# A change to a kernel

A Trainium2 kernel in raw Bass. Each change is traced through the code before it is run; then its result is given, and at the end why.

## The inputs

From the reference program:

~~~python
D_MODEL = 1024
BATCH = 1
SEQ = 256
DEPTH = 1
CHUNK = 64
D_POOL = D_MODEL // 2
POOL_WINDOWS = (2, 4, 8, 16)
POOL_GROUPS = len(POOL_WINDOWS)
POOL_GROUP_DIM = D_POOL // POOL_GROUPS
D_CONV = D_MODEL // 2
CONV_WIDTH = 3
D_IN = D_POOL + 3 * D_CONV + 2 * D_MODEL
N_KEYS = 128
N_EXPERTS = N_KEYS * N_KEYS
PEER_HEADS = 8
PEER_QUERY_DIM = 256
PEER_HALF = PEER_QUERY_DIM // 2
PEER_TOPK = 16
PEER_TOKEN_BLOCK = 128
RMS_EPS = 1e-6
DEPTH_2 = 2
N_A_LAYERS = DEPTH_2 // 2
N_B_LAYERS = DEPTH_2 - N_A_LAYERS
MEM_LEN = 256
MEM_HEADS = 4
MEM_HEAD_DIM = 64
MEM_W = MEM_HEADS * MEM_HEAD_DIM
MIX_W = D_MODEL
MAIN_W = MIX_W - MEM_W
GLA_HEADS = 4
GLA_DV = MAIN_W // GLA_HEADS
GLA_DK = GLA_DV // 2
GLA_RANK = 16
GLA_GATE_NORM = 16.0
GLA_CHUNK = 16
NSA_HEADS = 12
NSA_GROUPS = 4
NSA_HEAD_DIM = MAIN_W // NSA_HEADS
NSA_REP = NSA_HEADS // NSA_GROUPS
CMP_BLOCK = 32
CMP_STRIDE = 16
CMP_HIDDEN = 128
SEL_BLOCK = 64
SEL_TOPK = 16
WINDOW = 512
Q_BLOCK = 64
REL_BUCKETS = 32
def setup_inputs(seed=0):
    out = dict(first_inputs(seed))
    for name, value in second_inputs(seed + 1).items():
        if name != "x":
            out[name + "_2"] = value
    return out
def setup_inputs(seed=0):
    import zlib
    import numpy as np
    out = dict(_drawn_inputs(seed))
    spreads = {}
    factors = {'pool_scale': 3.101,
     'norm_mix_2': 5.157,
     'norm_mem_2': 8.0,
     'norm_ffn_2': 4.96,
     'conv_b_2': 8.0,
     'gla_b_gate_2': 8.0,
     'gla_out_norm_2': 8.0,
     'kv_norm_2': 8.0,
     'cmp_pos_2': 20.031,
     'cmp_b1_2': 200.0,
     'cmp_b2_2': 200.0,
     'final_norm_2': 22.917,
     'rel_bias_2': 3.903}
    for name, (base, spread) in spreads.items():
        noise = np.random.default_rng([zlib.crc32(name.encode()), seed]).standard_normal(out[name].shape)
        drawn = base * np.exp(spread * noise) if base else spread * noise
        out[name] = jnp.asarray(drawn.astype(out[name].dtype))
    for name, factor in factors.items():
        out[name] = (out[name] * factor).astype(out[name].dtype)
    return out
~~~

## The kernel

This version passes the check below. Parts that the changes do not touch are left out, as marked.

~~~python
import concourse.bass as bass
from concourse import mybir
from contextlib import ExitStack
S = 256
D = 1024
KT = D // 128
TT = S // 128
HEADS, TOPK, NKEYS = 8, 16, 128
UNITS = TT * HEADS
NBUF = 8
DEEP = 4
PAIRS = TOPK // 2
RING = 4
SLOT = 24 * 128
FT = 2816 // 128
PLAIN = 3
SEVEN = FT - PLAIN
GH, DK, DV = 4, 96, 192
LEVELS = 9
NC = (S - 32) // 16 + 1
# ... lines 21 to 28 stand in the diff
for _name, _c, _w in STREAM:
    SLOT0[_name] = _n
    _n += _c
GROUPS = [("mean_x", 1, DVE_), ("wina", 4, ACT_), ("mean_mem", 1, DVE_), ("bias", 2, ACT_), ("poolmap", 2, ACT_), ("mix", 8, DVE_),
          ("wout", 4, DVE_), ("mean_ffn", 1, DVE_), ("wqa", 1, DVE_), ("scores_a", 1, ACT_), ("woutb", 3, DVE_),
          ("wqb", 1, ACT_), ("scores_b", 1, ACT_), ("woutc", 1, DVE_), ("wqc", 1, ACT_), ("mean_ffn1", 1, DVE_), ("scores_c", 1, ACT_),
          ("wq3", 1, ACT_), ("scores_3", 1, ACT_), ("wq4", 1, ACT_), ("wqb1", 1, ACT_), ("scores_4", 1, ACT_),
          ("wq5", 1, ACT_), ("wqc1", 1, ACT_), ("scores_5", 1, ACT_), ("wq6", 1, ACT_), ("wqa1", 1, ACT_), ("scores_6", 1, ACT_),
# ... lines 37 to 46 stand in the diff
          ("wout1", 4, DVE_), ("mean_f1", 1, DVE_), ("ffn1", PLAIN, DVE_), ("mean_out", 1, DVE_)]
GROUP0, TAKER, TAKEN = {}, [], []
for _name, _c, _e in GROUPS:
    GROUP0[_name] = len(TAKER)
# ... lines 51 to 88 left out
CST = {}
_n = 0
for _name, _w in [("g_mix", 8), ("ident", 128), ("mean_d", 128), ("mean_dv", 128), ("iota", 16), ("seen", 2), ("flips", 6 * NC), ("own", 6)]:
    CST[_name] = _n
    _n += _w
CST_W = _n
class Steps:
    def __init__(self, eng, sem):
        self.eng, self.sem, self.n, self.at = eng, sem, 0, None
# ... lines 98 to 100 left out
    def join(self):
        self.eng.wait_ge(self.sem, self.n if self.at is None else self.at + (self.n - self.n0))
    def body(self, i, first, each):
        self.n0, self.each = self.n, each
        self.at = (i - first) * each + self.n
# ... lines 106 to 108 left out
        self.at = None
def program(nc, a, out):
# ... lines 111 to 114 left out
    with ctx:
        def sb(name, shape, dt=f32):
            return ctx.enter_context(nc.sbuf_tensor(name, shape, dt))
        def sem(name):
            return ctx.enter_context(nc.semaphore(name))
        wring = sb("wring", [128, RING, SLOT])
        xT = sb("xT", [128, KT, S])
        hT = sb("hT", [128, KT, S])
        cst = sb("cst", [128, CST_W])
# ... lines 124 to 127 left out
        eps = sb("eps", [128, 1])
        rstd = sb("rstd", [128, S])
# ... lines 130 to 133 left out
        def phase(at=0):
            free["at"] = at
        def take(*shape, rows=128):
            n = 1
            for d in shape:
                n *= d
            o = free["at"]
            free["at"] += n
            assert free["at"] <= AW, free["at"]
            v = arena[0:rows, o:o + n]
            if len(shape) == 2:
                v = v.rearrange("p (a b) -> p a b", b=shape[1])
            if len(shape) == 3:
                v = v.rearrange("p (a b c) -> p a b c", b=shape[1], c=shape[2])
            if len(shape) == 4:
                v = v.rearrange("p (a b c d) -> p a b c d", b=shape[1], c=shape[2], d=shape[3])
            return v
        def C(name, w, rows=128):
            return cst[0:rows, CST[name]:CST[name] + w]
        def P(name, i=0, w=1, rows=128):
            return prm[0:rows, PRM[name] + i:PRM[name] + i + w]
# ... lines 155 to 206 left out
        peer_o = arena[:, 0:TT * D].rearrange("p (a b) -> p a b", b=D)
        xgm = arena[:, 2048:4096].rearrange("p (k t) -> p k t", t=S)
        sq_both, sq_fin = memn
        phase()
# ... lines 211 to 217 stand in the diff
        reset = take(2, GH * S, rows=DK)
        xg = take(GH, S, rows=DK)
        ge = take(GH, S, rows=DK)
        cs = [take(GH, S, rows=DK) for _ in range(2)]
        dec = [take(GH, S, rows=DK) for _ in range(3)]
        qe = [take(GH, S, rows=DK) for _ in range(2)]
# ... lines 224 to 237 stand in the diff
        xgF = take(KT, S)
        phase()
# ... lines 240 to 256 left out
        kvc = take(4, S)
# ... lines 258 to 289 left out
        bank = [ctx.enter_context(nc.psum_tensor(f"bank{b}", [128, 512], f32)) for b in range(4)]
        wide = ctx.enter_context(nc.psum_tensor("wide", [128, 4, 512], f32))
# ... lines 292 to 298 left out
        w_full = [sem(f"w_full{r}") for r in range(RING)]
        d_full = [sem(f"d_full{r}") for r in range(RING)]
        group_full = sem("group_full")
        freed = {ACT_: sem("freed_by_act"), DVE_: sem("freed_by_dve")}
# ... lines 303 to 305 left out
        rooted = sem("rooted")
# ... lines 307 to 315 left out
        g_full = [sem(f"g_full{b}") for b in range(NBUF)]
        dots, gelu, wts, diags, v_used = sem("dots"), sem("gelu"), sem("wts"), sem("diags"), sem("v_used")
# ... lines 318 to 323 stand in the diff
        a_s, a_m, a_e, a_p, a_t, a_c, a_o, a_done = [sem(n) for n in (
            "att_scores", "att_max", "att_exp", "att_probs", "att_turned", "att_probsT", "att_sum", "att_out")]
# ... lines 326 to 349 left out
        def _(sp):
            sp.dma_start(cst[:, 0:8], a["cst"][:, 0:8]).then_inc(g_mix_in, 16)
# ... lines 352 to 355 left out
            for name, slots, width in STREAM:
                n0 = SLOT0[name]
                def load(slot, s, more=0):
# ... lines 359 to 365 left out
                    sp.dma_start(wring[:, (n0 + s) % RING, 0:width], a[name][slot]).then_inc(w_full[(n0 + s) % RING], 16)
                if name in ("ffn0", "ffn1"):
                    layer = int(name == "ffn1")
                    def load_up(s):
# ... lines 370 to 372 left out
                        sp.dma_start(wring[:, r, 0:2048], a[name][s][:, 0:2048]).then_inc(w_full[r], 16)
                    def load_down(s):
                        if s >= RING:
                            sp.wait_ge(f_down, layer * (FT - 1) + s - RING + 1)
                        elif layer:
                            sp.wait_ge(f_sum, 4)
                        else:
                            sp.wait_ge(group_full, USED[n0 + s - RING][1])
                        r = (n0 + s) % RING
                        sp.dma_start(wring[:, r, 2048:SLOT], a[name][s][:, 2048:SLOT]).then_inc(d_full[r], 16)
# ... lines 383 to 391 left out
                if name == "win":
                    for s in range(RING):
                        if s:
                            load(s, s)
                        if s == 0:
                            sp.dma_start(cst[:, 8:], a["cst"][:, 8:]).then_inc(loaded, 16)
# ... lines 398 to 401 left out
                    for r in range(2):
                        sp.dma_start(wring[:, r, 2048:SLOT], a["keys"][:, r]).then_inc(ends_in, 16)
                    for r in range(2):
                        sp.dma_start(wring[:, 2 + r, 2048:SLOT], a["wqa"][:, r]).then_inc(ends_in, 16)
# ... lines 406 to 415 left out
            for n in range(4):
                sp.wait_ge(normed, 8 * 10 + 2 * n + 2)
                sp.dma_start(out[:, 2 * n:2 * n + 2, :], hT[:, 2 * n:2 * n + 2, :]).then_inc(stored, 16)
            sp.wait_ge(stored, 64)
        @block.gpsimd
        def _(pool):
# ... lines 422 to 440 left out
            def weight_sums(layer, n):
# ... lines 442 to 446 left out
                pool.wait_ge(w_full[r % RING], 16 * (r // RING + 1))
# ... lines 448 to 456 left out
            def hidden_sums(layer, norms):
                b11, b12, b21, b22 = [hT[:, 4 * kh:4 * kh + 4, 128 * t:128 * t + 128] for kh in range(2) for t in range(2)]
                t1, t2, t3, t4 = [hsum[:, q] for q in range(4)]
                pool.wait_ge(normed, norms)
# ... lines 461 to 472 left out
            rows = a["rows"].tensor
# ... lines 474 to 561 left out
        def _(act):
            steps = Steps(act, sact)
            def copy(o, i, scale=1.0, func=ACT.Copy, bias=None):
                kw = {"bias": bias} if bias is not None else {}
                return nc.scalar.activation(o, i, func, scale=scale, **kw)
            def full(stage, i=0):
                act.wait_ge(group_full, GROUP0[stage] + i + 1)
                return bank[(GROUP0[stage] + i) % 4]
            def halves(b, rows=128):
                return b[0:rows, :].rearrange("p (a t) -> p a t", a=2)
# ... lines 572 to 575 left out
            def root(stage, i=0, rows=128, n=S):
                b = full(stage, i)[0:rows, 0:n]
                copy(b, b, func=ACT.Sqrt, bias=eps[0:rows]).then_inc(rooted, 1)
# ... lines 579 to 626 left out
            def queries(h, b):
                copy(qTa[:, 2 * h:2 * h + 2, :], halves(b)).then_inc(freed[ACT_], 1)
# ... lines 629 to 638 left out
            def memory(i):
                dst = memv[:, i // 2] if i % 2 else memk[:, i // 2]
                copy(dst, halves(full("memkv", i))).then_inc(freed[ACT_], 1)
            def both(t, k):
                return copy(sq_both[:, k, 128 * t:128 * t + 128], xT[:, k, 128 * t:128 * t + 128], func=ACT.Square,
                            scale=fin[:, 1, k:k + 1])
# ... lines 645 to 673 left out
            def keep_head(stage, h):
                copy(scores.rearrange("p (t h) n -> p t h n", t=TT)[:, :, h, :], halves(full(stage))).then_inc(freed[ACT_], 1)
# ... lines 676 to 684 left out
            for u in range(UNITS):
                k = u % DEEP
                for p in range(PAIRS):
                    n = u * PAIRS + p
                    if n == UNITS * PAIRS - 1:
                        for e in range(2):
# ... lines 691 to 694 left out
                            copy(diag[:, n % 4, e, :], ident, scale=wv[:, k, 2 * p + e:2 * p + e + 1]).then_inc(diags, 1)
# ... lines 696 to 704 left out
                    if u == HEADS and p == 0:
                        act.wait_ge(v_used, HEADS * TOPK)
                        copy(peer_o[:, 0, 0:512], wide[:, 2, :]).then_inc(peer_out, 1)
# ... lines 708 to 711 left out
            copy(peer_o[:, 1, 0:512], wide[:, 2, :]).then_inc(low_out, 1)
# ... lines 713 to 717 left out
            def expo(J):
# ... lines 719 to 721 left out
                for j in range(2):
                    src = wide[:, J % 2, j * S:(j + 1) * S]
# ... lines 724 to 728 left out
            def turned(J):
# ... lines 730 to 732 left out
                copy(Pt[:, J % 2], wide[:, 2, :].rearrange("p (a b) -> p a b", b=128)).then_inc(a_c, 1)
            def summed(J):
# ... lines 735 to 737 left out
                lo = 64 * (h % 2)
                copy(mo[lo:lo + 64, h // 2, :], wide[lo:lo + 64, 3, 0:S]).then_inc(a_done, 1)
            def decay(n):
# ... lines 741 to 743 left out
                copy(dec[n % 3], dec[n % 3], func=ACT.Exp, scale=-1.0 / 16).then_inc(g_exp, 1)
            def keep_v(i):
# ... lines 746 to 752 stand in the diff
            copy(glr, b[0:16, 0:S]).then_inc(freed[ACT_], 1)
            b = full("gla_qk0")
            act.wait_ge(scaled0, 2)
            copy(gq[:, 0:2, :], halves(b, DK), scale=float(DK) ** -0.5).then_inc(freed[ACT_], 1)
            for h in range(GH):
# ... lines 758 to 763 left out
            root("mean_fin")
            steps.join()
            act.wait_ge(freed[ACT_], TAKEN[GROUP0["gla_gate"] + 1])
            steps(copy(ge, xg, func=ACT.Abs))
            steps.join()
# ... lines 769 to 781 stand in the diff
            expo(1)
            keep_v(1)
# ... lines 784 to 797 left out
            summed(3)
            keep_v(3)
# ... lines 800 to 812 stand in the diff
                def lin(j, k):
                    act.wait_ge(group_full, j + (g0 + 1))
# ... lines 815 to 830 left out
                def silu(j, k):
                    act.wait_ge(f_conv, j + (k0 + 1))
                    copy(fsa[:, k % 2, :], fy[:, k % 2, 0, :], func=ACT.Silu).then_inc(f_silu, 1)
                def keep_product(j):
# ... lines 835 to 838 left out
                    copy(p1s, bank[(g0 + 3) % 4][:, 0:128]).then_inc(kept, 1)
# ... lines 840 to 875 left out
            for i in range(2):
                act.wait_ge(scaled, 4 + i + 1)
                copy(kvc[:, 2 * i:2 * i + 2, :], halves(full("kvc", i))).then_inc(freed[ACT_], 1)
            copy(nmq, halves(full("nsamq")), scale=0.125).then_inc(freed[ACT_], 1)
            copy(ngl, full("nsagl")[:, 0:72].rearrange("p (t g) -> p t g", t=TT), func=ACT.Sigmoid).then_inc(freed[ACT_], 1)
# ... lines 881 to 889 left out
            def queries1(i):
                copy(nq[:, 2 * i:2 * i + 2, :], halves(full(f"nsaq{i}")), scale=0.125).then_inc(freed[ACT_], 1)
            def keep_kv(i):
                copy(ksw[:, i] if i < 2 else vsw[:, i - 2], halves(full(f"kvs{i}"))).then_inc(freed[ACT_], 1)
# ... lines 894 to 900 left out
            def nsa_turned(J):
# ... lines 902 to 905 left out
                copy(nP[:, J % 2, 0:blocks, :], wide[:, 2, 0:blocks * 128].rearrange("p (a b) -> p a b", b=128)).then_inc(n_c, 1)
            def nsa_summed(J):
                m, base, tt = NSA[J]
                lo = 64 * base
# ... lines 910 to 950 left out
        def _(dve):
            steps = Steps(dve, sdve)
            V = nc.vector
            def full(stage, i=0):
                dve.wait_ge(group_full, GROUP0[stage] + i + 1)
                return bank[(GROUP0[stage] + i) % 4]
            def halves(b, rows=128):
                return b[0:rows, :].rearrange("p (a t) -> p a t", a=2)
            def norm(stage, src, outs):
# ... lines 960 to 978 left out
            def scale(stage, i=0):
# ... lines 980 to 1005 left out
            src = zp[0]
            for g in range(4):
# ... lines 1008 to 1013 left out
                src = dst
# ... lines 1015 to 1124 left out
            def join():
                steps.join()
                dve.sem_inc(fence["dve"])
            def select(u, step):
                k = u % DEEP
                t, h = divmod(u, HEADS)
                src = [scores[:, u, p * NKEYS:(p + 1) * NKEYS] for p in range(2)]
# ... lines 1132 to 1189 left out
            def weigh(u):
                k = u % DEEP
                for r in range(TOPK):
# ... lines 1193 to 1195 left out
                    V.tensor_tensor_reduce(out=G[:, n % NBUF, 0:D], in0=G[:, n % NBUF, 0:D],
                                           in1=wide[:, 0:2, :].rearrange("p a b -> p (a b)"),
                                           scale=1.0, scalar=0.0, op0=ALU.mult, op1=ALU.add,
# ... lines 1199 to 1231 left out
            def keep_sum(t):
                dve.wait_ge(v_used, HEADS * TOPK * (t + 1))
                V.tensor_copy(peer_o[:, t, 512:1024], wide[:, 3, :]).then_inc(peer_out, 1)
            def add_back(n, b):
# ... lines 1236 to 1239 left out
                if n < 2:
                    dve.drain().then_inc(freed[DVE_], 1)
# ... lines 1242 to 1261 left out
            for n in range(2, 4):
                dve.wait_ge(turned_back, n - 1)
                add_back(n, wide[:, n - 2, :])
                gain0(n)
            inverse("mean_mix0")
            b = full("gla_lr")
# ... lines 1268 to 1273 stand in the diff
            dve.wait_ge(late, 32)
            steps(V.scalar_tensor_tensor(out=xg, in0=xg, scalar=0.0, in1=ge, op0=ALU.min, op1=ALU.subtract))
            steps.join()
# ... lines 1277 to 1287 stand in the diff
            def keep_pairs(level):
                for t in range(TT if level < LEVELS - 1 else 1):
                    bv = full(f"gla_p{level}", t)[:].rearrange("p (h q) -> p h q", h=GH)
                    if level == 0:
                        ins = V.tensor_tensor(pairs[:, t], bv, ident.unsqueeze(1).broadcast_to([128, GH, 128]), ALU.mult)
                    elif level == LEVELS - 1:
                        ins = V.tensor_copy(pairs[:, 2], bv)
                    else:
                        dve.wait_ge(freed[DVE_], TAKEN[GROUP0[f"gla_p{level - 1}"] + t])
                        ins = V.copy_predicated(pairs[:, t], lvmask[:, level - 1, :].bitcast(u32).unsqueeze(1).broadcast_to(
                            [128, GH, 128]), bv)
                    ins.then_inc(freed[DVE_], 1)
            def maxi(J):
# ... lines 1301 to 1303 left out
                src = wide[:, J % 2, :].rearrange("p (a s) -> p a s", a=2)
# ... lines 1305 to 1307 left out
                V.tensor_reduce(m[:, J % 2, :], src, X, ALU.max, negate=True).then_inc(a_m, 1)
# ... lines 1309 to 1339 left out
            for n in range(6, LEVELS - 1):
                decayed(n)
# ... lines 1342 to 1365 stand in the diff
            finish(hT, xT, P("norm_ffn", 0, 8))
            scale("ffn0", 1)
            def ffn(stage, layer):
                g0, k0 = GROUP0[stage], layer * FT
                d0 = TAKEN[g0] - 1
                wcol = PRM["ffn_w"] + layer * 132
                def tap(j, k, tap_, c):
# ... lines 1373 to 1379 left out
                    src = bank[(g0 + k) % 4][:, c * S:c * S + S - sh] if plain else fu[:, k % 2, c, 0:S - sh]
                    return V.scalar_tensor_tensor(out=fy[:, k % 2, c, sh:S], in0=src, scalar=w_,
                                                  in1=fy[:, k % 2, c, sh:S], op0=ALU.mult, op1=ALU.add)
                def hidden(j, k):
                    dve.wait_ge(f_silu, j + (k0 + 1))
                    if not isinstance(j, int) or j >= 2:
                        dve.wait_ge(f_down, j + (layer * (FT - 1) - 1))
# ... lines 1387 to 1391 left out
                def tile(j):
                    far_taps(j, j)
                    steps.join()
                    tap(j, j, 1, 0).then_inc(f_conv, 1)
                    tap(j, j, 1, 1).then_inc(freed[DVE_], 1)
                    dve.wait_ge(freed[DVE_], j + (d0 + 1))
                    hidden(j, j)
                def seven(j, k, before=None):
                    n, m0 = j - PLAIN, layer * SEVEN
                    b1, b2, b3, b4 = [bank[(g0 + q) % 4] for q in (3, 0, 1, 2)]
                    def join(o, product_, own, i, after=0):
                        dve.wait_ge(prod, n * 7 + (7 * m0 + product_))
                        if after:
                            dve.wait_ge(joined, n * 7 + (7 * m0 + after))
                        V.tensor_tensor(o, own, i, ALU.add).then_inc(joined, 1)
# ... lines 1407 to 1436 left out
                tap(FT - 1, FT - 1, 1, 0).then_inc(f_conv, 1)
# ... lines 1438 to 1456 left out
            dve.wait_ge(freed[ACT_], TAKEN[GROUP0["nsagl"]])
# ... lines 1458 to 1465 left out
            V.tensor_tensor(hb, b[:, 0:136].rearrange("p (k n) -> p k n", k=2)[:, :, 16], P("cmp_b1", 0, 2), ALU.add).then_inc(c_b, 1)
# ... lines 1467 to 1470 left out
            for base in range(2):
                lo = 64 * base
# ... lines 1473 to 1475 left out
            V.tensor_tensor(v90, b[0:6 * NC, 64:192].rearrange("p (g d) -> p g d", g=2),
                            P("cmp_b2v", 0, 64, rows=6 * NC).unsqueeze(1).broadcast_to([6 * NC, 2, 64]), ALU.add)\
                .then_inc(freed[DVE_], 1)
            dve.wait_ge(freed[DVE_], TAKEN[GROUP0["cmp_out"]])
# ... lines 1480 to 1489 left out
            V.tensor_tensor(cE, sv, cm.unsqueeze(2).broadcast_to([128, 24, NC]), ALU.add).then_inc(c_e, 1)
            dve.drain().then_inc(freed[DVE_], 1)
# ... lines 1492 to 1501 left out
            V.tensor_tensor(cE, cE, cr.unsqueeze(2).broadcast_to([128, 24, NC]), ALU.mult).then_inc(c_p, 1)
# ... lines 1503 to 1545 left out
        def _(pe):
            MM = nc.tensor.matmul
            def begin(stage, i=0):
                g = GROUP0[stage] + i
                if g >= 4:
                    pe.wait_ge(freed[TAKER[g - 4]], TAKEN[g - 4])
                return bank[g % 4]
            def slot(name, i):
                n = SLOT0[name] + i
                pe.wait_ge(w_full[n % RING], 16 * (n // RING + 1))
                return wring[:, n % RING, :]
# ... lines 1557 to 1581 left out
            def project(w, src, b, rows=128, tiles=2, kt=KT, width=None, norms=None):
                width = width or rows
                for m in range(tiles):
                    for k in range(kt):
                        if norms is not None and m == 0:
                            pe.wait_ge(normed, norms + k + 1)
                        ins = MM(b[0:rows, m * S:(m + 1) * S], w[:, (m * kt + k) * width:(m * kt + k) * width + rows],
                                 src[:, k, :], start=k == 0, stop=k == kt - 1)
                return ins
            def done(ins, stage=None):
                ins.then_inc(group_full, 1)
# ... lines 1593 to 1600 left out
            def win_seven(n):
# ... lines 1602 to 1624 left out
                else:
                    pe.wait_ge(freed[DVE_], TAKEN[GROUP0["mean_mem"]])
# ... lines 1627 to 1663 left out
            def tokens(w, src, b, t, ms=(0, 1), norms=None):
                for m in ms:
                    for k in range(KT):
                        if norms and m == 0:
                            pe.wait_ge(normed, norms + k + 1)
# ... lines 1669 to 1704 left out
            def between(u, p):
# ... lines 1706 to 1748 left out
                elif u == UNITS - 1 and p == 0:
                    pe.wait_ge(gained0, 8)
# ... lines 1751 to 1757 stand in the diff
                    ins = nc.tensor.transpose(b[:, k * 128:(k + 1) * 128],
                                              peer_o[:, t, (4 * k4 + k) * 128:(4 * k4 + k + 1) * 128], ident)
# ... lines 1760 to 1766 left out
            def lead(stage, b, w, rows, m, t):
                for k in range(KT):
                    if t and stage == "gla_lr":
                        pe.wait_ge(gained0, 8 + k + 1)
                    ins = MM(b[0:rows, m * S + 128 * t:m * S + 128 * t + 128],
                             w[:, (m * KT + k) * rows:(m * KT + k + 1) * rows], xgm[:, k, 128 * t:128 * t + 128],
                             start=k == 0, stop=k == KT - 1)
                return ins
# ... lines 1775 to 1786 left out
            pe.wait_ge(freed[DVE_], TAKEN[GROUP0["wqa"]])
# ... lines 1788 to 1831 left out
            back(2, wide[:, 0, :]).then_inc(turned_back, 1)
            pe.wait_ge(peer_out, 3)
            back(3, wide[:, 1, :]).then_inc(turned_back, 1)
# ... lines 1835 to 1844 stand in the diff
                b = begin(f"gla_v{i}")
                for k in range(KT):
                    ins = MM(b[:, 0:384], hT[:, k, t * 128:(t + 1) * 128], w[:, k * 384:(k + 1) * 384],
# ... lines 1848 to 1854 stand in the diff
                    pe.wait_ge(g_qk, level)
                kk, qq = (gk, gq) if level == 0 else (ke[(level - 1) % 2], qe[(level - 1) % 2])
# ... lines 1857 to 1863 left out
            def give():
                pe.wait_ge(a_done, JOBS0.stop)
                pe.wait_ge(freed[ACT_], TAKEN[GROUP0["gla_v3"]])
# ... lines 1867 to 1888 stand in the diff
                if J - 2 >= (0 if layer == 0 else JOBS1.start):
                    pe.wait_ge(a_m, J - 1)
                    pe.wait_ge(a_e, J - 1)
                for j in range(2):
                    lo = 64 * (h % 2)
# ... lines 1894 to 1920 left out
            for h in range(GH):
                if h % 2 == 0:
                    b = begin("gla_gate", h // 2)
                ins = MM(b[0:DK, (h % 2) * S:(h % 2 + 1) * S], P("w_gate_up", DK * h, DK, rows=16), glr, start=True, stop=True)
                if h % 2:
                    done(ins)
            b = begin("mean_fin")
            pe.wait_ge(fin_done, 8)
# ... lines 1929 to 1939 stand in the diff
            score(0)
            score(1)
            pair(2)
            gla_v(1)
# ... lines 1944 to 1961 left out
            gla_g(0)
            give()
# ... lines 1964 to 1982 stand in the diff
                    MM(wide[:, n, :], zero[:, 0:128], zero[:], start=True, stop=False)
                def up(j, mean=None):
                    b = begin(stage, j)
                    w = slot(stage, j)
                    done(raw(w, xgF, b, gains, mean) if j < 2 else project(w, hT, b))
                def up_seven(j, k):
# ... lines 1989 to 2000 left out
                    if isinstance(j, int):
                        pe.wait_ge(w_full[r % RING], 16 * (r // RING + 1))
                    else:
                        pe.wait_ge(w_full[r % RING], up_seven.i * 16 + 16 * (r // RING + 1))
# ... lines 2005 to 2010 left out
                    if not later:
                        pe.wait_ge(h_sums, 4 * layer + 4)
                        pe.wait_ge(freed[DVE_], TAKEN[g0 + 2])
# ... lines 2014 to 2029 left out
                def down(j, k, last=False):
                    pe.wait_ge(f_hid, j + (k0 + 1))
                    pe.wait_ge(d_full[(n0 + k) % RING], down_loads(k) if isinstance(j, int) else up_seven.i * 16 + down_loads(k))
# ... lines 2033 to 2042 left out
                pe.wait_ge(normed, norms)
# ... lines 2044 to 2068 left out
            pe.wait_ge(freed[ACT_], TAKEN[GROUP0["nsamq"]])
# ... lines 2070 to 2093 left out
            def nsa_score(J):
                m, base, tt = NSA[J]
                lo, w = 64 * base, 128 * (tt + 1)
# ... lines 2097 to 2135 left out
            def wout1(n, half):
# ... lines 2137 to 2142 left out
                src = naT[:, k, :] if k < 6 else moT1[:, k - 6, :]
# ... lines 2144 to 2173 left out
            pe.wait_ge(freed[DVE_], TAKEN[GROUP0["cmp_out"]])
# ... lines 2175 to 2213 left out
def pack(w, width=128):
    kt, nt = w.shape[0] // 128, w.shape[1] // width
    t = w.reshape(kt, 128, nt, width).transpose(2, 1, 0, 3).reshape(nt // 2, 2, 128, kt * width)
    return t.transpose(0, 2, 1, 3).reshape(nt // 2, 128, 2 * kt * width)
def moving(w):
    return w.reshape(w.shape[0] // 128, 128, -1).transpose(1, 0, 2).reshape(1, 128, -1)
def layout(i):
    import numpy as np
    f = np.float32
    cat = np.concatenate
    col = lambda v: v.reshape(-1, 128).T
    L = {}
# ... lines 2226 to 2231 left out
    wq = pack(i["w_q"][0])
    L["wqa"], L["wq"] = wq[0].reshape(128, 2, 1024), wq[[1, 2, 5, 6, 7]]
    L["wq3"], L["wq4"] = wq[3].reshape(128, 2, 1024), wq[4].reshape(128, 2, 1024)
    L["keys"] = i["sub_keys"][0].transpose(3, 0, 1, 2).reshape(128, 2, 1024)
# ... lines 2236 to 2251 stand in the diff
        L[f"ffn{l}"] = cat([ab, down.reshape(FT, 128, D)], 2)
    kv = i["w_kv_shared_2"].reshape(D, 6, 256)
    L["kvc"] = cat([pack(kv[:, n]) for n in (0, 1)])
    L["kvs"] = cat([pack(kv[:, n]) for n in (2, 4)] + [moving(kv[:, n]) for n in (3, 5)])
# ... lines 2256 to 2267 left out
    def put(name, v):
        p[0:v.shape[0], PRM[name]:PRM[name] + v.shape[1]] = v
# ... lines 2270 to 2274 left out
    put("kv_norm", col(i["kv_norm_2"]))
    put("final_norm", col(i["final_norm_2"]))
    put("pool_scale", col(i["pool_scale"][0]))
    put("conv_w", i["conv_w"][0].reshape(3, 4, 128).transpose(2, 1, 0).reshape(128, 12))
# ... lines 2279 to 2285 stand in the diff
    put("group_w", i["pool_group_w"][0].transpose(1, 0, 2).reshape(128, 512))
    put("cmp_w2k", np.tile(i["cmp_w2_2"][0], (1, 2)))
    put("cmp_w2v", i["cmp_w2_2"][1])
    put("w_gate_up", i["gla_w_gate_up_2"][0])
# ... lines 2290 to 2305 left out
    L["invcnt"] = np.tile(np.stack([1.0 / np.minimum(t + 1, w) for w in (2, 4, 8, 16)]).astype(f)[None], (128, 1, 1))
    L["reset"] = np.tile(np.stack([np.arange(GH * S) % n != 0 for n in (16, S)]).astype(f)[None], (DK, 1, 1))
# ... lines 2308 to 2319 left out
def kernel(**inputs):
# ... lines 2321 to 2327 left out
    a["rows"] = nc.dram_tensor("rows_dram", (12, 896), f32, kind="Internal").ap()
# ... lines 2329 to 2334 left out
~~~

## The check

Each version is built for the chip and then run in the instruction-level simulator with its race detector on. The run must end, and the outputs must be finite and agree with the reference within bounds. A version can fail by a data race, a semaphore race, a deadlock, NaN or inf, wrong values, a read of memory that it has not written, or a refusal by the build. The simulator fills memory that was never written with NaN and refuses most reads of bytes that still belong to an earlier tile.

## Change 1, to the kernel above

~~~diff
--- before.py
+++ after.py
@@ -21,8 +21,8 @@
 EPS = 1e-6
 ACT_, DVE_ = "act", "dve"
 STREAM = [("win", 16, 2048), ("mix", 4, 2048), ("wout", 4, 2048), ("wq", 5, 2048),
-          ("memkv", 4, 2048), ("glalr", 1, 128), ("glaqk", 4, 1536), ("glamq", 1, 2048), ("glav", 2, 3072), ("glag", 4, 1536),
-          ("wout0", 4, 2560), ("ffn0", FT, 3072), ("kvc", 2, 2048), ("nsamq", 1, 2048), ("nsagl", 1, 288), ("nsaq", 3, 2048), ("kvs", 4, 2048),
+          ("memkv", 4, 2048), ("glalr", 1, 128), ("glaqk", 3, 2048), ("glamq", 1, 2048), ("glav", 2, 3072), ("glag", 3, 2048),
+          ("wout0", 4, 2048), ("ffn0", FT, 3072), ("kvc", 2, 2048), ("nsamq", 1, 2048), ("nsagl", 1, 288), ("nsaq", 3, 2048), ("kvs", 4, 2048),
           ("wout1", 4, 2048), ("ffn1", FT, 3072)]
 SLOT0 = {}
 _n = 0
@@ -37,10 +37,10 @@
           ("wq7", 1, ACT_), ("scores_ab1", 1, ACT_), ("scores_7", 1, ACT_), ("scores_c1", 1, ACT_),
           ("memkv", 4, ACT_),
           ("peer_back", 2, DVE_), ("gla_lr", 1, ACT_), ("mean_mix0", 1, DVE_), ("gla_qk0", 1, ACT_),
-          ("gla_gate", 2, ACT_), ("mean_fin", 1, DVE_), ("gla_qk1", 3, ACT_), ("gla_p0", 2, DVE_), ("gla_v0", 1, ACT_), ("gla_mq", 1, ACT_), ("gla_p1", 2, DVE_),
+          ("gla_gate", 2, ACT_), ("mean_fin", 1, DVE_), ("gla_qk1", 2, DVE_), ("gla_v0", 1, ACT_), ("gla_p0", 2, DVE_), ("gla_mq", 1, ACT_), ("gla_p1", 2, DVE_),
           ("gla_p2", 2, DVE_), ("gla_v1", 1, ACT_), ("gla_p3", 2, DVE_), ("gla_p4", 2, DVE_), ("gla_v2", 1, ACT_), ("gla_p5", 2, DVE_),
           ("gla_p6", 2, DVE_), ("gla_v3", 1, ACT_), ("gla_p7", 2, DVE_), ("gla_p8", 1, DVE_), ("gla_g0", 1, ACT_), ("gla_g1", 1, ACT_),
-          ("gla_ms", 2, DVE_), ("gla_g2", 1, ACT_), ("gla_g3", 1, ACT_), ("wout0", 4, DVE_),
+          ("gla_ms", 2, ACT_), ("gla_g2", 1, ACT_), ("wout0", 4, DVE_),
           ("mean_f0", 1, DVE_), ("ffn0", PLAIN, DVE_), ("mean_kv", 1, DVE_), ("kvc", 2, ACT_), ("nsamq", 1, ACT_), ("nsagl", 1, ACT_),
           ("cmp_hid", 1, ACT_), ("nsaq0", 1, ACT_), ("cmp_out", 1, DVE_), ("nsaq1", 1, ACT_), ("nsaq2", 1, ACT_),
           ("kvs0", 1, ACT_), ("cmp_s", 1, DVE_), ("kvs1", 1, ACT_), ("kvs2", 1, ACT_), ("cmp_pT", 1, ACT_), ("kvs3", 1, ACT_),
@@ -211,7 +211,8 @@
         sqC = take(KT, S)
         gq = take(GH, S, rows=DK)
         gk = take(GH, S, rows=DK)
-        gg = take(2 * GH, S, rows=DK)
+        gg = take(6, S)
+        moT = take(2, S)
         gmq = take(2, S)
         glr = take(S, rows=16)
         gv = take(TT, GH * DV)
@@ -224,14 +225,13 @@
         ke = [take(GH, S, rows=DK) for _ in range(2)]
         lvmask = take(LEVELS - 2, 128)
         pairs = take(3, GH, 128)
-        rinv = take(GH, S, rows=DK)
-        moT = take(2, S)
+        rinv = take(GH, S)
+        gout = take(6, S)
         attE = take(2, 2, S)
         attP = take(2, 4, 128)
         attm = take(2, 2)
         atts = take(2, 2)
         attr = take(2, 2)
-        gout = sqC[0:DK]
         phase(AW - KT * S)
         sqF = take(KT, S)
         phase(KT * S)
@@ -318,6 +318,7 @@
         peer_out = sem("peer_out")
         v_low, low_out, turned_back = sem("v_low_half"), sem("low_half_out"), sem("turned_back")
         gained0, scaled0, sq_done, fin_done = sem("gained_mix0"), sem("scaled_mix0"), sem("squares_both"), sem("squares_fin")
+        qk_kept = sem("qk_whole_heads_kept")
         onehot_in, bias_dram = sem("onehot_in"), sem("bias_dram")
         g_l, g_cs, g_dif, g_exp, g_qk, g_done, g_sq, g_out = [sem(n) for n in (
             "gate_logs", "gate_sums", "gla_to_middle", "gla_decay", "gla_decayed", "gla_summed", "gla_squared", "gla_out")]
@@ -746,7 +747,7 @@
                 c, t = divmod(i, 2)
                 copy(gv[:, t, 384 * c:384 * c + 384], full(f"gla_v{i}")[:, 0:384]).then_inc(freed[ACT_], 1)
             def keep_g(i):
-                copy(gg[:, 2 * i:2 * i + 2, :], halves(full(f"gla_g{i}"), DK), func=ACT.Silu).then_inc(freed[ACT_], 1)
+                copy(gg[:, 2 * i:2 * i + 2, :], halves(full(f"gla_g{i}")), func=ACT.Silu).then_inc(freed[ACT_], 1)
             b = full("gla_lr")
             act.wait_ge(scaled0, 1)
             act.wait_ge(fin_done, 8)
@@ -769,13 +770,14 @@
             steps(copy(ge, ge, func=ACT.Exp, scale=-1.0))
             steps.join()
             copy(ge, ge, func=ACT.Ln, bias=1.0).then_inc(g_l, 1)
-            copy(gq[:, 2:4, :], halves(full("gla_qk1", 0), DK), scale=float(DK) ** -0.5).then_inc(freed[ACT_], 1)
-            copy(gk[:, 0:2, :], halves(full("gla_qk1", 1), DK)).then_inc(freed[ACT_], 1)
+            b = full("gla_qk1", 0)
+            copy(gq[:, 2, :], b[0:DK, 0:S], scale=float(DK) ** -0.5)
+            copy(gk[:, 0, :], b[0:DK, S:2 * S]).then_inc(qk_kept, 1)
+            copy(gk[:, 1:3, :], halves(full("gla_qk1", 1), DK)).then_inc(qk_kept, 1)
             decay(0)
+            keep_v(0)
             decay(1)
-            copy(gk[:, 2:4, :], halves(full("gla_qk1", 2), DK)).then_inc(freed[ACT_], 1)
             decay(2)
-            keep_v(0)
             copy(gmq, halves(full("gla_mq")), scale=0.125).then_inc(freed[ACT_], 1)
             decay(3)
             expo(0)
@@ -800,13 +802,12 @@
             keep_g(0)
             act.wait_ge(g_done, 1)
             for n in range(2):
-                copy(sqC[0:DK, 4 * n:4 * n + 4, :], wide[0:DK, 2 * n:2 * n + 2, :].rearrange("p a (b t) -> p (a b) t", b=2),
+                copy(sqC[:, 4 * n:4 * n + 4, :], wide[:, 2 * n:2 * n + 2, :].rearrange("p a (b t) -> p (a b) t", b=2),
                      func=ACT.Square).then_inc(g_sq, 1)
             keep_g(1)
             for i in range(2):
-                root("gla_ms", i, DK, 2 * S)
+                copy(rinv.rearrange("p (q i) t -> p i q t", i=2)[:, i], halves(full("gla_ms", i)), func=ACT.Sqrt, bias=eps[:]).then_inc(freed[ACT_], 1)
             keep_g(2)
-            keep_g(3)
             def ffn(stage, layer):
                 steps.join()
                 g0, k0 = GROUP0[stage], layer * FT
@@ -1268,6 +1269,9 @@
             V.tensor_tensor(b[0:16, 0:S], b[0:16, 0:S], rstd[0:16, :], ALU.mult).then_inc(scaled0, 1)
             finish(hT, xT, fin[:, 2, :])
             b = full("gla_qk0")
+            for m in range(2):
+                V.scalar_tensor_tensor(out=gq[32 * m:32 * m + 32, 3, :], in0=b[DK:128, m * S:(m + 1) * S], scalar=float(DK) ** -0.5,
+                                       in1=rstd[DK:128, :], op0=ALU.mult, op1=ALU.mult)
             V.tensor_tensor(halves(b, DK), halves(b, DK), rstd[0:DK, :].unsqueeze(1).broadcast_to([DK, 2, S]), ALU.mult).then_inc(scaled0, 1)
             norm("mean_fin", xT, [(xT, "g_final", 0)])
             dve.wait_ge(g_l, 1)
@@ -1277,11 +1281,19 @@
             for n in range(2):
                 V.tensor_tensor_scan(cs[n].rearrange("p h t -> p (h t)"), reset[:, n, :], xg.rearrange("p h t -> p (h t)"),
                                      0.0, ALU.mult, ALU.add).then_inc(g_cs, 1)
+            b = full("gla_qk1", 0)
+            dve.wait_ge(qk_kept, 1)
+            V.tensor_scalar(gq[64:DK, 3, :], b[DK:128, 0:S], float(DK) ** -0.5, None, ALU.mult)
+            V.tensor_copy(gk[0:32, 3, :], b[DK:128, S:2 * S]).then_inc(freed[DVE_], 1)
+            b = full("gla_qk1", 1)
+            dve.wait_ge(qk_kept, 2)
+            V.tensor_copy(gk[32:64, 3, :], b[DK:128, 0:S])
+            V.tensor_copy(gk[64:DK, 3, :], b[DK:128, S:2 * S]).then_inc(freed[DVE_], 1)
             def decayed(n):
                 if n >= 2:
                     dve.wait_ge(group_full, GROUP0[f"gla_p{n - 1}"] + 2)
                 elif n == 0:
-                    dve.wait_ge(freed[ACT_], TAKEN[GROUP0["gla_qk1"] + 2])
+                    dve.wait_ge(freed[DVE_], TAKEN[GROUP0["gla_qk1"] + 1])
                 dve.wait_ge(g_exp, n + 1)
                 V.tensor_tensor(qe[n % 2], gq, dec[n % 3], ALU.mult)
                 V.tensor_tensor(ke[n % 2], gk, dec[n % 3], ALU.mult).then_inc(g_qk, 1)
@@ -1342,24 +1354,20 @@
                 keep_pairs(n)
             keep_pairs(LEVELS - 1)
             for h in range(GH):
-                b = full("gla_ms", h // 2)
-                if h % 2 == 0:
-                    norm.n += 1
-                    dve.wait_ge(rooted, norm.n)
-                steps(V.reciprocal(rinv[:, h, :], b[0:DK, (h % 2) * S:(h % 2 + 1) * S]))
+                lo = 64 * (h % 2)
+                dve.wait_ge(freed[ACT_], TAKEN[GROUP0["gla_ms"] + h % 2])
+                steps(V.reciprocal(rinv[:, h, :], rinv[:, h, :]))
                 steps.join()
-                steps(V.tensor_tensor(gout[:, 2 * h:2 * h + 2, :], wide[0:DK, h, :].rearrange("p (b t) -> p b t", b=2),
-                                      rinv[:, h, :].unsqueeze(1).broadcast_to([DK, 2, S]), ALU.mult))
-                if h % 2:
-                    dve.drain().then_inc(freed[DVE_], 1)
-            steps.join()
-            for h in range(GH):
-                dve.wait_ge(freed[ACT_], TAKEN[GROUP0[f"gla_g{h}"]])
-                for v in range(2):
-                    j = 2 * h + v
-                    ins = V.scalar_tensor_tensor(out=gout[:, j, :], in0=gout[:, j, :], scalar=P("out_norm", v, rows=DK),
-                                                 in1=gg[:, j, :], op0=ALU.mult, op1=ALU.mult)
-                ins.then_inc(g_out, 1)
+                steps(V.tensor_tensor(gout[:, h, :], wide[:, h, 0:S], rinv[:, h, :], ALU.mult))
+                steps(V.tensor_tensor(gout[lo:lo + 64, 4 + h // 2, :], wide[lo:lo + 64, h, S:2 * S], rinv[lo:lo + 64, h, :], ALU.mult))
+                dve.wait_ge(freed[ACT_], TAKEN[GROUP0[f"gla_g{h // 2}"]])
+                steps.join()
+                V.scalar_tensor_tensor(out=gout[:, h, :], in0=gout[:, h, :], scalar=P("out_norm", 0), in1=gg[:, h, :],
+                                       op0=ALU.mult, op1=ALU.mult).then_inc(g_out, 1)
+            dve.wait_ge(freed[ACT_], TAKEN[GROUP0["gla_g2"]])
+            for j in range(4, 6):
+                V.scalar_tensor_tensor(out=gout[:, j, :], in0=gout[:, j, :], scalar=P("out_norm", 1), in1=gg[:, j, :],
+                                       op0=ALU.mult, op1=ALU.mult).then_inc(g_out, 1)
             add_groups("wout0", xgF, P("norm_ffn", 0, 8))
             inverse("mean_f0")
             scale("ffn0", 0)
@@ -1751,7 +1759,7 @@
                     lead("gla_lr", begin("gla_lr"), slot("glalr", 0), 16, 0, 0)
                 elif u == UNITS - 1 and p in (2, 4):
                     b = begin("gla_qk0") if p == 2 else bank[GROUP0["gla_qk0"] % 4]
-                    lead("gla_qk0", b, slot("glaqk", 0), DK, p // 2 - 1, 0)
+                    lead("gla_qk0", b, slot("glaqk", 0), 128, p // 2 - 1, 0)
             def back(n, b):
                 t, k4 = divmod(n, 2)
                 for k in range(4):
@@ -1835,10 +1843,10 @@
             done(lead("gla_lr", bank[GROUP0["gla_lr"] % 4], slot("glalr", 0), 16, 0, 1))
             done(mean_both(1, bank[GROUP0["mean_mix0"] % 4], 4))
             for m in range(2):
-                ins = lead("gla_qk0", bank[GROUP0["gla_qk0"] % 4], slot("glaqk", 0), DK, m, 1)
+                ins = lead("gla_qk0", bank[GROUP0["gla_qk0"] % 4], slot("glaqk", 0), 128, m, 1)
             done(ins)
             def gla_qk(stage, i, slot_):
-                done(project(slot("glaqk", slot_), hT, begin(stage, i), rows=DK, norms=None if i else 32))
+                done(project(slot("glaqk", slot_), hT, begin(stage, i), norms=None if i else 32))
             def gla_v(i):
                 c, t = divmod(i, 2)
                 w = slot("glav", c)
@@ -1848,7 +1856,7 @@
                              start=k == 0, stop=k == KT - 1)
                 done(ins)
             def gla_g(i):
-                done(project(slot("glag", i), hT, begin(f"gla_g{i}"), rows=DK))
+                done(project(slot("glag", i), hT, begin(f"gla_g{i}")))
             def pair(level):
                 last = level == LEVELS - 1
                 if level:
@@ -1867,22 +1875,24 @@
                 pe.wait_ge(freed[DVE_], TAKEN[GROUP0["gla_p8"]])
                 for h in range(GH):
                     for v in range(2):
-                        cols = slice(h * DV + v * DK, h * DV + (v + 1) * DK)
+                        c0 = 128 * h if v == 0 else 512 + 128 * (h // 2)
+                        cols = slice(c0, c0 + 128)
                         o = v * S
-                        MM(wide[0:DK, h, o:o + 128], gv[:, 0, cols], pairs[:, 0, h, :], start=True, stop=True)
-                        MM(wide[0:DK, h, o + 128:o + 256], gv[:, 1, cols], pairs[:, 1, h, :], start=True, stop=False)
-                        ins = MM(wide[0:DK, h, o + 128:o + 256], gv[:, 0, cols], pairs[:, 2, h, :], start=False, stop=True)
+                        MM(wide[:, h, o:o + 128], gv[:, 0, cols], pairs[:, 0, h, :], start=True, stop=True)
+                        MM(wide[:, h, o + 128:o + 256], gv[:, 1, cols], pairs[:, 1, h, :], start=True, stop=False)
+                        ins = MM(wide[:, h, o + 128:o + 256], gv[:, 0, cols], pairs[:, 2, h, :], start=False, stop=True)
                 ins.then_inc(g_done, 1)
             def mean_squares():
-                for h in range(GH):
-                    pe.wait_ge(g_sq, h // 2 + 1)
-                    if h % 2 == 0:
-                        b = begin("gla_ms", h // 2)
-                    for v in range(2):
-                        ins = MM(b[0:DK, (h % 2) * S:(h % 2 + 1) * S], C("mean_dv", DK, rows=DK), sqC[0:DK, 2 * h + v, :],
-                                 start=v == 0, stop=v == 1)
-                    if h % 2:
-                        done(ins)
+                pe.wait_ge(g_sq, 2)
+                for i in range(2):
+                    b = begin("gla_ms", i)
+                    lo = 64 * i
+                    for q in range(2):
+                        h = 2 * q + i
+                        MM(b[:, q * S:(q + 1) * S], C("mean_dv", 128), sqC[:, 2 * h, :], start=True, stop=False)
+                        ins = MM(b[:, q * S:(q + 1) * S], cst[lo:lo + 64, CST["mean_dv"]:CST["mean_dv"] + 128],
+                                 sqC[lo:lo + 64, 2 * h + 1, :], start=False, stop=True)
+                    done(ins)
             def score(J):
                 layer, kind, h, tt = JOBS[J]
                 _, _, _, _, _, _, mq = job_bufs(layer)
@@ -1929,11 +1939,11 @@
             for k in range(2):
                 ins = MM(b[:, 0:S], C("mean_d", 128), sq_fin[:, k, :], start=k == 0, stop=k == 1)
             done(ins)
-            for i in range(3):
+            for i in range(2):
                 gla_qk("gla_qk1", i, i + 1)
-            pe.wait_ge(freed[ACT_], TAKEN[GROUP0["gla_qk1"] + 2])
+            gla_v(0)
+            pe.wait_ge(freed[DVE_], TAKEN[GROUP0["gla_qk1"] + 1])
             pair(0)
-            gla_v(0)
             done(project(slot("glamq", 0), hT, begin("gla_mq")))
             pair(1)
             pe.wait_ge(freed[ACT_], TAKEN[GROUP0["gla_mq"]])
@@ -1964,19 +1974,27 @@
             gla_g(1)
             mean_squares()
             gla_g(2)
-            gla_g(3)
+            def wout0(i, n):
+                k = (6, 7, 0, 1, 2, 3, 4, 5)[n]
+                if n == 0:
+                    begin("wout0", i)
+                    slot("wout0", i)
+                if k < 6:
+                    pe.wait_ge(g_out, k + 1)
+                b = bank[(GROUP0["wout0"] + i) % 4]
+                w = wring[:, (SLOT0["wout0"] + i) % RING, :]
+                src = gout[:, k, :] if k < 6 else moT[:, k - 6, :]
+                for m in range(2):
+                    o = (m * KT + k) * 128
+                    ins = MM(b[:, m * S:(m + 1) * S], w[:, o:o + 128], src, start=n == 0 and m == 0, stop=n == KT - 1 and m == 1)
+                if n == KT - 1:
+                    done(ins)
+            for n in range(4):
+                for i in range(4):
+                    wout0(i, n)
             for i in range(4):
-                b = begin("wout0", i)
-                w = slot("wout0", i)
-                for m in range(2):
-                    for n, k in enumerate((8, 9, 0, 1, 2, 3, 4, 5, 6, 7)):
-                        if i == 0 and m == 0 and k < 8 and k % 2 == 0:
-                            pe.wait_ge(g_out, k // 2 + 1)
-                        rows = DK if k < 8 else 128
-                        src = gout[:, k, :] if k < 8 else moT[:, k - 8, :]
-                        o = (m * 10 + k) * 128
-                        ins = MM(b[:, m * S:(m + 1) * S], w[0:rows, o:o + 128], src, start=n == 0, stop=n == 9)
-                done(ins)
+                for n in range(4, KT):
+                    wout0(i, n)
             def ffn(stage, layer, norms, gains, mean):
                 g0, n0, k0 = GROUP0[stage], SLOT0[stage], layer * FT
                 for n in range(4):
@@ -2236,16 +2254,17 @@
     mk = i["w_mem_kv_2"]
     L["memkv"] = cat([x for l in range(2) for x in (pack(mk[l][:, 0:256]), moving(mk[l][:, 256:512]))])
     gw = i["gla_w_in_2"][0]
-    L["glaqk"] = pack(gw[:, 0:768], DK)
-    L["glag"] = pack(gw[:, 1536:2304], DK)
+    own = np.arange(GH * DK).reshape(GH, DK)
+    keys = cat([x for h in range(3) for x in (own[h], own[3, 32 * h:32 * h + 32])])
+    vals = np.arange(GH * DV).reshape(GH, DV)
+    vals = cat([vals[:, 0:128].reshape(-1), vals[:, 128:DV].reshape(-1)])
+    L["glaqk"] = pack(cat([gw[:, keys], gw[:, GH * DK + keys]], 1))
+    L["glag"] = pack(gw[:, 1536 + vals])
     L["glamq"] = pack(gw[:, 2320:2576])
     L["glalr"] = moving(gw[:, 2304:2320])
-    L["glav"] = cat([moving(gw[:, 768:1152]), moving(gw[:, 1152:1536])])
+    L["glav"] = cat([moving(gw[:, 768 + vals[0:384]]), moving(gw[:, 768 + vals[384:768]])])
     wo = i["w_out_2"]
-    rows = np.zeros((10, 128, D), f)
-    rows[0:8, 0:DK] = wo[0][0:768].reshape(8, DK, D)
-    rows[8:10] = wo[0][768:].reshape(2, 128, D)
-    L["wout0"] = pack(rows.reshape(1280, D))
+    L["wout0"] = pack(cat([wo[0][vals], wo[0][768:]]))
     for l in range(2):
         up, down = i["w_up_2"][l], i["w_down_2"][l]
         ab = up.reshape(KT, 128, 2, FT, 128).transpose(3, 1, 2, 0, 4).reshape(FT, 128, 2048)
@@ -2279,7 +2298,8 @@
     put("ffn_w", i["conv_w_2"].reshape(2, 3, 2 * FT, 128).transpose(3, 0, 2, 1).reshape(128, -1))
     put("ffn_b", i["conv_b_2"].reshape(2 * 2 * FT, 128).T)
     put("b_gate", i["gla_b_gate_2"][0].reshape(GH, DK).T)
-    put("out_norm", i["gla_out_norm_2"][0].reshape(2, DK).T)
+    g = i["gla_out_norm_2"][0]
+    put("out_norm", np.stack([g[0:128], np.tile(g[128:DV], 2)], 1))
     put("cmp_b1", i["cmp_b1_2"].T)
     put("cmp_b2k", np.tile(i["cmp_b2_2"][0], 2)[:, None])
     put("cmp_b2v", np.tile(i["cmp_b2_2"][1][None], (6 * NC, 1)))
~~~

### Trace

1. Hunks in order.
- STREAM: `glaqk` and `glag` become 3 slots of 2048; `wout0` width 2048.
- GROUPS: `gla_qk1` 2 groups, taker DVE; `gla_v0` before `gla_p0`; `gla_ms` taker ACT; `gla_g3` gone.
- Arena: `gg`, `rinv`, `gout` on 128 rows; `moT` moved; `gout` no longer aliases `sqC`.
- New semaphore `qk_kept`.
- ACT: `keep_g` on 128 rows; copies of `gq[:, 2]`, `gk[:, 0:3]`; `keep_v(0)` earlier; squares on 128 rows; Sqrt into `rinv`.
- DVE: head 3 gathered from PSUM partitions 96:128; new wait in `decayed(0)`; output loop rewritten.
- PE: `lead`, `project`, `give` on 128 rows; `mean_squares`, `wout0` rewritten.
- Host: columns permuted by `keys`, `vals`; `out_norm` rebuilt.

2. Do the q and k columns land correctly? `keys` holds 3 × (96 + 32) = 384 columns, so `pack` yields 6 tiles: slot 0 = q0, q1; slot 1 = q2, k0; slot 2 = k1, k2, each 2·8·128 = 2048 wide. Rows 96:128 carry head 3's pieces. DVE writes `gq[0:32, 3]`, `gq[32:64, 3]` from `gla_qk0`; `gq[64:96, 3]`, `gk[0:32, 3]` from `gla_qk1` 0; `gk[32:64, 3]`, `gk[64:96, 3]` from `gla_qk1` 1. Every row has a writer. `gla_qk0` comes from the raw `xgm`, and its new instruction multiplies by `rstd`; `gla_qk1` comes from `hT` and takes only the scale. Consistent.

3. Operand legality of the added DVE instructions. The `scalar_tensor_tensor` has `in0=b[DK:128]` in PSUM, `in1=rstd[DK:128, :]` in SBUF, both at partition 96, an immediate scalar and one PSUM input. The Trainium skill, "VectorE: DVE Perf Modes", makes the refusal and the hang depend on SBUF inputs starting apart; here there is one SBUF input. Each moves 32 partitions between quadrant starts 96 → 0, 32, 64. In the output loop `wide`, `rinv`, `gout` share `lo`. All fp32. Whether the builder restricts a partition shift is not in the printed lines.

4. Bank `gla_qk0`. The new reads precede the in-place `tensor_tensor(...).then_inc(scaled0, 1)` on DVE's strict FIFO queue and touch partitions 96:128, which that write (0:96) leaves alone. ACT reads after `wait_ge(scaled0, 2)` and then raises `freed[ACT_]`, so PE reuses the bank only after both readers.

5. Banks `gla_qk1`. ACT reads 0:96; the second copy raises `qk_kept` to 1, the next to 2. DVE reads after `qk_kept` ≥ 1 and ≥ 2 and raises `freed[DVE_]` once per group, after `mean_fin`'s release in `norm`, matching GROUPS. One producer, monotone waits. `decayed(0)` and PE's wait before `pair(0)` use `TAKEN[gla_qk1 + 1]`, which follows DVE's six pieces and, through `qk_kept`, ACT's copies. `gq[:, 0:2]` was copied earlier on ACT's FIFO. Covered.

6. A wait cycle here? With mean_fin = M: qk1 = M+1, M+2; v0 = M+3; p0 = M+4, M+5; mq = M+6; p1 = M+7, M+8. `begin(v0)` needs M−1 (gate 1), freed before ACT's own `TAKEN[gla_gate + 1]` wait. `begin(mq)` needs M+2, p1 needs M+3 and M+4. ACT runs copies, `decay(0)`, `keep_v(0)`, `decay(1)`, `decay(2)`, `gmq`. DVE's new block stands after the scans and needs only PE's qk1 groups and ACT's copies, which follow the `g_l` increment. `keep_v(0)` needs v0, which PE issues without any decay. ACT's release order gate, v0, mq agrees with GROUPS. The waits inside `decay` are left out. No cycle in the printed lines.

7. `give`. `gv` is written by `keep_v` as columns 0:384 and 384:768 of `vals`. v = 0 takes `128*h`; v = 1 takes 512 (h = 0, 1) or 640 (h = 2, 3), whose rows 0:64 are the even head's tail and 64:128 the odd head's. The other half is finite surplus. Per bank the triples are sequential: the third matmul adds onto the second with no `start` between. `wide[:, h]` is fully written before the 128-row Square, which puts (h, v) at `sqC[:, 2h+v]`.

8. `mean_squares`. Group i holds h = i and i + 2, `lo = 64*i = 64*(h % 2)`: the real tail rows. Sum over 128 + 64 = 192 = DV; `mean_dv` is 128 wide in CST, its host fill is left out. Is the 64-row matmul a row-tile collision? It writes the bank that the 128-row matmul just wrote. The Trainium skill, "PSUM — Partial Sum Buffer", names as colliding two writes from different row tiles of one tiling mode into one bank × quadrant. Bank i receives only row tile `lo` and full-array matmuls that overlap its rows; tiles 0 and 64 go to different banks. Operand starts agree at `lo`. The q = 1 `start` clears bits after q = 0 has closed.

9. `rinv`. View `(q i)` index [:, i, q] is head 2q + i, matching the halves. ACT raises `freed[ACT_]` in the order g0, g1, ms0, ms1, g2, as in GROUPS. DVE waits `TAKEN[gla_ms + h % 2]`. ACT's reads of `wide` end before `g_sq` = 2, which precedes the ms groups, so DVE's `wide` reads do not meet ACT's. Both `root` calls go with both `norm.n += 1` waits, so `rooted` stays in count. Both DVE releases go with the taker change.

10. Output loop. Each dependent step has `steps.join()` before it. `gout[:, 4]` is written by h = 0 (0:64) and h = 1 (64:128), `gout[:, 5]` by h = 2, 3, all joined inside their trips. `gg` tiles 0–3 come from g0, g1 (`h // 2`), tiles 4, 5 from g2, waited. `out_norm` column 1 is the tail gain tiled twice. `g_out` counts 1..6, tile k ready at k + 1, the value PE waits for.

11. `wout0`. Four groups open four banks and four ring slots (RING = 4). `begin` needs G−4..G−1 = g1, ms0, ms1, g2, all freed by ACT with no wout0 result. The slots follow glav 1 and glag 0–2, consumed before; the `load` waits and USED are left out. In each bank only (n = 0, m = 0) has `start`; (n = 0, m = 1) finds cleared bits on disjoint columns and overwrites, the idiom that the PSUM page of the Trainium skill allows. Rows `wo[0][vals]` match tiles 0–5, `moT` tiles 6, 7; `give` waited on `a_done`. `done` order 0..3.

12. Space, in words: before 2048 + 256 (`gmq` to `rinv` unchanged) with `gg` 2048, `moT` 512; after `gg` 1536, `moT` 512, `gout` 1536: growth 1024 words, 4 KiB. AW is left out, so the total cannot be compared with it. `gout` and attention buffers shift up 1024 words, towards `sqF` at `AW - KT*S`; `sqF`'s writer follows the wout0 groups, which follow all `gout` reads only at group 3. `gout` ends 2054 + words of attention buffers below the phase end, at least 2048, so it lies below `sqF`. `xgF` (2048:4096) covers `gq`, `gk`, dead by then; `moT` starts at 5632.

13. Weighing. No fault follows from the printed lines. Open risks: the 4 KiB growth, slot counts in unprinted lines, partition-shifted copies. The riskiest new release is DVE's of the `gla_qk1` banks, which ACT reads too; `dve.wait_ge(qk_kept, 1)` and `dve.wait_ge(qk_kept, 2)` make it cover ACT's copies. The version should pass.

Verdict before the run: it passes the check (chance of passing: 70 in 100).

### Result

The version passed the check. It also gave the right result on a Trainium2 chip.

## Why change 1 passed

A near version failed with a data race:

~~~text
PsumBankConflict: PSUM bank conflict (core 0): PE WRITE(bank3) and the earlier PE WRITE(bank3) both use PSUM bank 3, partitions 0-31, and nothing orders them: the earlier instruction is PE instruction #1744 and engine PE is only synchronized with PE instructions through #1726. PSUM collision: two Tensor Engine matmuls from different row tiles (stationary operands at SBUF partitions 0 and 64, tiling mode 64x128) write the same PSUM bank quadrant (partitions 0-127 and 0-127) without ordering. The PE array runs different row tiles of one tiling mode concurrently; on trn2 this is NRT error 1004 (PSUM_COLLISION) at 4 or more fp32 columns per matmul and silently wrong sums at 1-2 columns.
[cut]
~~~

From that version to this one:

~~~diff
--- before.py
+++ after.py
@@ -807,5 +807,5 @@
             keep_g(1)
             for i in range(2):
-                copy(rinv[:, 2 * i:2 * i + 2, :], halves(full("gla_ms", i)), func=ACT.Sqrt, bias=eps[:]).then_inc(freed[ACT_], 1)
+                copy(rinv.rearrange("p (q i) t -> p i q t", i=2)[:, i], halves(full("gla_ms", i)), func=ACT.Sqrt, bias=eps[:]).then_inc(freed[ACT_], 1)
             keep_g(2)
             def ffn(stage, layer):
@@ -1356,5 +1356,5 @@
             for h in range(GH):
                 lo = 64 * (h % 2)
-                dve.wait_ge(freed[ACT_], TAKEN[GROUP0["gla_ms"] + h // 2])
+                dve.wait_ge(freed[ACT_], TAKEN[GROUP0["gla_ms"] + h % 2])
                 steps(V.reciprocal(rinv[:, h, :], rinv[:, h, :]))
                 steps.join()
@@ -1884,14 +1884,14 @@
                 ins.then_inc(g_done, 1)
             def mean_squares():
-                for h in range(GH):
-                    pe.wait_ge(g_sq, h // 2 + 1)
-                    if h % 2 == 0:
-                        b = begin("gla_ms", h // 2)
-                    lo = 64 * (h % 2)
-                    MM(b[:, (h % 2) * S:(h % 2 + 1) * S], C("mean_dv", 128), sqC[:, 2 * h, :], start=True, stop=False)
-                    ins = MM(b[:, (h % 2) * S:(h % 2 + 1) * S], cst[lo:lo + 64, CST["mean_dv"]:CST["mean_dv"] + 128],
-                             sqC[lo:lo + 64, 2 * h + 1, :], start=False, stop=True)
-                    if h % 2:
-                        done(ins)
+                pe.wait_ge(g_sq, 2)
+                for i in range(2):
+                    b = begin("gla_ms", i)
+                    lo = 64 * i
+                    for q in range(2):
+                        h = 2 * q + i
+                        MM(b[:, q * S:(q + 1) * S], C("mean_dv", 128), sqC[:, 2 * h, :], start=True, stop=False)
+                        ins = MM(b[:, q * S:(q + 1) * S], cst[lo:lo + 64, CST["mean_dv"]:CST["mean_dv"] + 128],
+                                 sqC[lo:lo + 64, 2 * h + 1, :], start=False, stop=True)
+                    done(ins)
             def score(J):
                 layer, kind, h, tt = JOBS[J]
~~~

The tightest place is `mean_squares`, where the change adds 64-row matmuls whose operands start at partition `lo`. The Trainium skill, "PSUM — Partial Sum Buffer", states the rule: TensorE writes from different row tiles of one tiling mode into one bank × quadrant collide, and software must order them.

The near version took `b = begin("gla_ms", h // 2)` with `lo = 64 * (h % 2)`. Heads 0 and 1 shared a bank, so row tiles 0 and 64 both wrote partitions 0-127 of it, with only queue order between them. Its message names that: "stationary operands at SBUF partitions 0 and 64, tiling mode 64x128", in bank 3. The message gives instruction #1744, not a source line, but `gla_ms` starts at group 87 in GROUPS and 87 % 4 = 3, so bank 3 is the bank of heads 0 and 1, and `mean_squares` is the only TensorE code that differs. Message and skill page agree.

This version groups by parity: `b = begin("gla_ms", i)`, `lo = 64 * i`, `h = 2 * q + i`. Group 0 holds heads 0 and 2 at row tile 0, group 1 heads 1 and 3 at row tile 64, in banks 3 and 0. The readers follow: the `(q i)` view of `rinv` stores head 2q + i, and DVE waits on `TAKEN[GROUP0["gla_ms"] + h % 2]`. The chip run gave the right result.

The trace in hindsight. Step 8 decided it: each `gla_ms` bank gets one row tile.

False in step 12: "before 2048 + 256" fits nothing; before, `gg` 2048 plus `moT` 512 is 2560, after 3584, so the growth of 1024 words stands. "2054 + words ... at least 2048": the attention buffers total 1024 + 1024 + 12 = 2060, so `gout` still lies below `sqF`. Only the attention buffers shift up 1024 words; `gout` is a new allocation that aliased `sqC` before.

Resting on left-out lines: step 6 (`decay` waits), 8 (`mean_dv` fill), 11 (`load`, USED), 12 (AW, `sqF`'s writer). Step 5 took the order for `gq[:, 0:2]` from ACT's FIFO, with some intervening lines unprinted, and `mean_fin`'s release from the unprinted body of `norm`.

The pass settles the space growth, slot counts and the builder's acceptance of partition-shifted copies; the chip run confirms their values.

To carry over. When a change adds matmuls on fewer than 128 rows with operands starting at different partitions, list for each PSUM bank which row tiles write it. Give two row tiles of one tiling mode that write one bank × quadrant separate banks or quadrants, or put a wait that covers the earlier write, or an explicit drain, between them; the readers' indices and waits must follow any regrouping.
